# A change to a kernel

A Trainium2 kernel in Tile. Each change is traced through the code before it is run; then its result is given, and at the end why.

## The inputs

From the reference program:

~~~python
D_MODEL = 1024
BATCH = 1
SEQ = 256
DEPTH = 2
GRID_W = 64
CTX_LEN = 256
HEAD_DIM = 64
D_MIX = D_MODEL
CONV_CH = D_MIX // 4
NA_HEADS = (3 * D_MIX // 8) // HEAD_DIM
NA_DIM = NA_HEADS * HEAD_DIM
SW_HEADS = (D_MIX - CONV_CH - NA_DIM) // HEAD_DIM
SW_KV_HEADS = 2
SW_DIM = SW_HEADS * HEAD_DIM
SW_KV_DIM = SW_KV_HEADS * HEAD_DIM
CONV_WIDTH = 3
NA_WIN_R = 8
NA_WIN_C = 16
NA_QB = 16
NA_KB = NA_QB + NA_WIN_C
SW_RADIUS = 128
SW_BLOCK = 128
ROPE_THETA = 10000.0
D_FF = 2816
N_EXPERTS = 8
TOP_K = 2
D_FF_EXPERT = 3584
N_DENSE = (DEPTH + 1) // 2
N_MOE = DEPTH // 2
EPS = 1e-6
NEG_INF = -1e30
Q_SPLITS = [CONV_CH, 2 * CONV_CH, 3 * CONV_CH, 3 * CONV_CH + NA_DIM]
KV_OFF = 3 * CONV_CH + NA_DIM + SW_DIM
KV_SPLITS = [NA_DIM, 2 * NA_DIM, 2 * NA_DIM + SW_KV_DIM]
KV_WIDTH = 2 * NA_DIM + 2 * SW_KV_DIM
D_IN = KV_OFF + KV_WIDTH
kernel_name = "hybrid_ctxprefix_conv_natten_swa_moe"
_drawn_inputs = setup_inputs
def setup_inputs(seed: int = 0) -> dict:
    key = jax.random.key(seed)
    ks = iter(jax.random.split(key, 24))
    def nrm(shape, scale):
        return jax.random.normal(next(ks), shape, jnp.float32) * scale
    return {
        'x': nrm((BATCH, SEQ, D_MODEL), 1.0),
        'c': nrm((BATCH, D_MODEL), 1.0),
        'ctx': nrm((BATCH, CTX_LEN, D_MODEL), 1.0),
        'c_ctx': nrm((D_MODEL,), 1.0),
        'w_ada': nrm((DEPTH, D_MODEL, 6 * D_MODEL), 0.5 * D_MODEL ** -0.5),
        'b_ada': nrm((DEPTH, 6 * D_MODEL), 0.02),
        'g_norm1': 1.0 + nrm((DEPTH, D_MODEL), 0.02),
        'g_norm2': 1.0 + nrm((DEPTH, D_MODEL), 0.02),
        'w_in': nrm((DEPTH, D_MODEL, D_IN), D_MODEL ** -0.5),
        'conv_w': nrm((DEPTH, CONV_WIDTH, CONV_CH), CONV_WIDTH ** -0.5),
        'na_rpb': nrm((DEPTH, NA_HEADS, 2 * NA_WIN_R - 1, 2 * NA_WIN_C - 1), 0.1),
        'sw_sink': nrm((DEPTH, SW_HEADS), 0.5),
        'g_mix': 1.0 + nrm((DEPTH, D_MIX), 0.02),
        'w_out': nrm((DEPTH, D_MIX, D_MODEL), D_MIX ** -0.5),
        'ffn_w_gate': nrm((N_DENSE, D_MODEL, D_FF), D_MODEL ** -0.5),
        'ffn_w_up': nrm((N_DENSE, D_MODEL, D_FF), D_MODEL ** -0.5),
        'ffn_w_down': nrm((N_DENSE, D_FF, D_MODEL), D_FF ** -0.5),
        'w_router': nrm((N_MOE, D_MODEL, N_EXPERTS), D_MODEL ** -0.5),
        'moe_w_gate': nrm((N_MOE, N_EXPERTS, D_MODEL, D_FF_EXPERT), D_MODEL ** -0.5),
        'moe_w_up': nrm((N_MOE, N_EXPERTS, D_MODEL, D_FF_EXPERT), D_MODEL ** -0.5),
        'moe_w_down': nrm((N_MOE, N_EXPERTS, D_FF_EXPERT, D_MODEL), D_FF_EXPERT ** -0.5),
        'g_final': 1.0 + nrm((D_MODEL,), 0.02),
    }
def setup_inputs(seed=0):
    import zlib
    import numpy as np
    out = dict(_drawn_inputs(seed))
    spreads = {}
    factors = {'g_norm1': 3.727,
     'g_norm2': 3.225,
     'na_rpb': 8.0,
     'sw_sink': 8.0,
     'g_mix': 4.162,
     'g_final': 2.737}
    for name, (base, spread) in spreads.items():
        noise = np.random.default_rng([zlib.crc32(name.encode()), seed]).standard_normal(out[name].shape)
        drawn = base * np.exp(spread * noise) if base else spread * noise
        out[name] = __import__('jax').numpy.asarray(drawn.astype(out[name].dtype))
    for name, factor in factors.items():
        out[name] = (out[name] * factor).astype(out[name].dtype)
    return out
~~~

## The kernel

This version passes the check below. Parts that the changes do not touch are left out, as marked.

~~~python
from contextlib import ExitStack
import numpy as np
import concourse.bass as bass
import concourse.tile as tile
from concourse import mybir
from concourse._compat import with_exitstack
F32 = mybir.dt.float32
F32R = mybir.dt.float32r
I32 = mybir.dt.int32
AF = mybir.ActivationFunctionType
OP = mybir.AluOpType
AX = mybir.AxisListType
PSUM = bass.MemoryType.PSUM
D = 1024
KC = D // 128
SEQ = 256
NTOK = 512
# ... lines 18 to 21 left out
NE = 8
# ... lines 23 to 25 left out
SLOTS = 128
# ... lines 27 to 29 left out
WCOLS = 2048
AHEAD = 2
DMA_NS = 2900
LAG_NS = 0
_C_LAYOUT = [("ident", 128), ("sel", 8), ("tri", 128), ("iota", 128), ("tie", 64),
             ("order", 24), ("perm", 128), ("cos", 256), ("sin", 256), ("nam", 64), ("band", 512)]
# ... lines 36 to 42 stand in the diff
    i = np.arange(128)
    c["ident"] = np.eye(128)
    c["tri"] = (i[:, None] < i[None, :]).astype(np.float32)
    perm = np.zeros((128, 128))
    for m in range(128):
        if (m // 16) % 2 == 0:
# ... lines 49 to 67 left out
    c["order"] = np.broadcast_to(np.concatenate([RANK_AT, 32.0 * np.array(GROUPS), e]), (128, 24))
# ... lines 69 to 72 left out
    return np.ascontiguousarray(np.concatenate([np.asarray(c[n], np.float32) for n, _ in _C_LAYOUT], axis=1))
# ... lines 74 to 77 left out
class _Fill:
# ... lines 79 to 81 left out
        self.after = []
# ... lines 83 to 85 left out
    def step(self):
        while self.gens:
            try:
                t = next(self.gens[0])
                for x in self.after:
                    x[0] -= 1
                self.run_after(0)
                return t
            except StopIteration:
                self.gens.pop(0)
        if self.after:
            self.after.pop(0)[1]()
            return 1
        return None
# ... lines 100 to 102 left out
    def pull(self, ns):
# ... lines 104 to 107 left out
        while self.credit > 0:
            t = self.step()
# ... lines 110 to 112 left out
    def need(self, flag):
        while flag not in self.flags:
            assert self.step() is not None, flag
    def drain(self):
        while self.step() is not None:
            pass
class _Tensor:
    def __init__(self, eng):
        self.eng, self.ns = eng, 0.0
    def matmul(self, out, lhsT, rhs, **kw):
        self.ns += max(64, out.free_size()) * (4 if rhs.dtype == F32 else 1) / 2.4 / (4 if lhsT.shape[-1] == 32 else 1)
        return self.eng.matmul(out, lhsT, rhs, **kw)
    def transpose(self, out, in_, ident):
        self.ns += 107
        return self.eng.transpose(out, in_, ident)
class _Stream:
    def __init__(self, nc, units, ahead, now=None):
        self.nc, self.units, self.ahead = nc, units, ahead
        self.pools = []
        self.n_dma = self.n_conv = self.pos = 0
        self.raw, self.H, self.L, self.own = {}, {}, {}, {}
# ... lines 134 to 145 stand in the diff
            t = p[0].tile([128, WCOLS], F32, name=p[6], bufs=p[1])
            self.raw[self.n_dma] = t
            self.own[self.n_dma] = [p, None]
            self.free = max(self.free, self.now()) + DMA_NS
            self.here[self.n_dma] = self.free + LAG_NS
            for dst, src in u["dma"](t):
                self.nc.sync.dma_start(dst, src)
            self.n_dma += 1
    def conv(self, v):
        if v != self.n_conv or v >= self.n_dma:
            return False
        if self.units[v]["conv"]:
            p = min(self.pools, key=lambda p: p[5] - p[4])
# ... lines 159 to 162 left out
            self.H[v] = p[3].tile([128, WCOLS], F32R, name="wH", bufs=p[4])
            self.L[v] = p[3].tile([128, WCOLS], F32R, name="wL", bufs=p[4])
            n = self.units[v]["n"]
            w = self.units[v]["piece"]
            for i in range(0, n, w):
                self.pending.append((v, i, min(w, n - i), i + w >= n))
        self.n_conv += 1
        return True
    def tick(self):
        if not self.pending:
            self.look(self.pos - 1)
        if not self.pending:
            return
        v, i, w, last = self.pending.pop(0)
        s = slice(i, i + w)
        self.nc.scalar.activation(self.H[v][:, s], self.raw[v][:, s], AF.Copy)
        self.nc.vector.tensor_tensor(self.L[v][:, s], self.raw[v][:, s], self.H[v].bitcast(F32)[:, s],
                                     op=OP.subtract)
        if last:
            self.own[v][0][2] -= 1
            self.pump()
    def flush(self):
        while self.pending:
            self.tick()
    def get(self):
        u = self.pos
        self.pos += 1
        self.pump()
        while self.n_conv <= u:
            assert self.conv(self.n_conv)
        while any(p[0] <= u for p in self.pending):
            self.tick()
        self.look(u)
        return u
# ... lines 197 to 202 stand in the diff
    def done(self, u):
        if self.units[u]["conv"]:
            self.own[u][1][5] -= 1
        else:
            self.own[u][0][2] -= 1
        self.pump()
        self.look(u)
@with_exitstack
def tile_hybrid_moe(ctx: ExitStack, tc: tile.TileContext, I, out, dbg=None, stop=None):
# ... lines 212 to 214 left out
    def mpool(name, side=None, space=None, bufs=1):
        kw = {}
        if space is not None:
            kw["space"] = space
        if side is not None:
            kw["side"] = side
        return tc.tile_pool(name=name, bufs=bufs, **kw)
# ... lines 222 to 224 left out
    ringR = ctx.enter_context(mpool("ringR", LEFT))
# ... lines 226 to 235 left out
    def unit(f, conv=True, n=WCOLS, piece=512):
        return {"dma": f, "conv": conv, "n": n, "piece": piece}
    w_ada, w_in, w_out = I["w_ada"], I["w_in"], I["w_out"]
    def ada_unit(s, j, l=0):
        return unit(w2(w_ada[l], 6 * D, s * D + j * 256), conv=False)
    def kv_units(l):
        w = w_in[l]
        return [unit(cat(w2(w, D_IN, 1536, n=768, kc=2, k0=p * 256, width=896),
                         w2(w, D_IN, 2432, n=128, kc=2, k0=p * 256, dst0=768, width=896)), n=1792, piece=896)
                for p in range(4)]
# ... lines 246 to 260 left out
    for l, secs, at in ((0, (2, 3, 4), (0, 0, 0, 0, 0, 0, 0)), (1, (3, 4, 5), (0, 0, 0, 0, 0, 0, 0))):
# ... lines 262 to 267 left out
    def mix_units(l):
        return [w_in_unit(l, it[1]) if it[0] == "w" else ada_unit(it[2], it[3], it[1]) for it in MIX[l]]
    def wout_units(l):
        return [unit(w2(w_out[l], D, j * 256)) for j in range(4)]
    wg0, wu0, wd0 = I["ffn_w_gate"][0], I["ffn_w_up"][0], I["ffn_w_down"][0]
    FHALF = [(0, 12), (12, 10)]
    FFN = []
    ada1 = [("ada", 0, 5, j) for j in range(4)] + [("ada", 1, s_, j) for s_ in range(3) for j in range(4)]
    for hf, (f0, nf) in enumerate(FHALF):
        for j in range(nf // 2):
            FFN.append(("gu", hf, j))
            FFN += [ada1.pop(0) for _ in range(2 if hf == 0 else 1) if ada1]
        for oh in range(2):
            for a in range(0, nf, 4):
                FFN.append(("dn", hf, oh, a))
                FFN += [ada1.pop(0) for _ in range(1) if ada1]
    assert not ada1
    def ffn_units():
        us = []
        for it in FFN:
            if it[0] == "ada":
                us.append(ada_unit(it[2], it[3], it[1]))
            elif it[0] == "gu":
                f0 = FHALF[it[1]][0]
                us += [unit(w2(w, D_FF, (f0 + 2 * it[2]) * 128)) for w in (wg0, wu0)]
            else:
                _, hf, oh, a = it
                f0, nf = FHALF[hf]
                m = min(4, nf - a)
                us.append(unit(w2(wd0, D, oh * 512, n=512, kc=m, k0=(f0 + a) * 128, width=512), n=m * 512))
        return us
    mg, mu, md = I["moe_w_gate"][0], I["moe_w_up"][0], I["moe_w_down"][0]
    def w2_at(srcs, e, pitch, *a, **kw):
        size = srcs.shape[1] * srcs.shape[2]
        def f(t):
            return [(dst, bass.AP(tensor=srcs.tensor, offset=e * size + src.offset, ap=src.ap))
                    for dst, src in w2(srcs[0], pitch, *a, **kw)(t)]
        return f
    who = {0: 0}
    numi = []
    def expert(p):
        if p not in who:
            who[p] = nc.values_load(numi[0][0:1, p:p + 1], engines=[mybir.EngineType.SP], min_val=0, max_val=NE - 1)
        return who[p]
# ... lines 312 to 318 stand in the diff
                v = t.rearrange("p (k b c) -> p k b c", k=kc, b=2)
                out, e = [], expert(p)
                for b, srcs in enumerate((mg, mu)):
                    src = srcs[0][h * kc * 128:(h + 1) * kc * 128, f0:f0 + n].rearrange("(k p) c -> p k c", p=128)
# ... lines 323 to 329 stand in the diff
        prev = None
        for p in range(NE):
            for r, (f0, n) in enumerate(ROUNDS):
                if n < 1024:
                    us += [both(p, f0, n, h) for h in range(n * KC * 2 // WCOLS)]
                else:
                    kc = WCOLS // n
                    for w in (mg, mu):
                        us += [late(w, p, FE, f0, n=n, kc=kc, k0=h * kc * 128, width=n) for h in range(KC // kc)]
                if prev:
                    us += down(*prev)
                prev = (p, r)
        return us + down(*prev)
    def rest_units():
        us = []
        def down(e, b):
            if (e, b) == (NE - 1, NB - 1):
                return [unit(w2(md[e], D, h * 512, n=512, kc=4, k0=b * FB, width=512), piece=1024) for h in range(2)]
            return [unit(w2(md[e], D, 0, n=1024, kc=2, k0=b * FB + h * 256, width=1024), piece=1024)
                    for h in range(2)]
        prev = None
        for e in range(NE):
            for b in range(NB):
                for w in (mg, mu):
                    us += [unit(w2(w[e], FE, b * FB, n=512, kc=4, k0=h * 512, width=512), piece=1024)
                           for h in range(2)]
                if prev:
                    us += down(*prev)
                prev = (e, b)
        return us + down(*prev)
# ... lines 360 to 366 stand in the diff
    hx = ExitStack()
    xpool = hx.enter_context(mpool("xpool", RIGHT))
    xT = xpool.tile([128, KC, NTOK], F32, name="xT")
    hh = ExitStack()
    hpool = hh.enter_context(mpool("hpool", RIGHT))
    hH = hpool.tile([128, KC, NTOK], F32R, name="hH")
# ... lines 373 to 375 left out
    xin = bp.tile([128, 4, D], F32, name="xin")
# ... lines 377 to 382 left out
    C = {}
    o = 0
    cts = []
    for part, pl in ((_C_LAYOUT[:_C_KEEP], cst), (_C_LAYOUT[_C_KEEP:_C_MOE], None), (_C_LAYOUT[_C_MOE:-1], xpool)):
        w = sum(n for _, n in part)
        ct = pl.tile([128, w], F32, name="ct") if pl else None
        cts.append((ct, I["consts"][:, o:o + w]))
        o += w
        if not pl:
            continue
        p = 0
        for n, w in part:
# ... lines 395 to 406 left out
    ident = C["ident"]
# ... lines 408 to 439 left out
        for _ in range(3):
# ... lines 441 to 466 left out
        for i, kc in enumerate(kcs):
# ... lines 468 to 479 left out
    def halves_of(t, n):
        parts = [t[:, i, hs(v)] for i in range(n) for v in range(2)]
# ... lines 482 to 485 left out
        for kc in range(KC):
# ... lines 487 to 508 left out
        for _ in range(n):
            next(gen, None)
    def residual(l, g, items, sqa, pl):
        add = None
        for kc, ps, v in items:
# ... lines 514 to 537 left out
        raw = st.raw[u].rearrange("p (k c) -> p k c", c=256)
        for kc in range(KC):
# ... lines 540 to 552 left out
        mp = big_tile()
# ... lines 554 to 588 left out
    for kc in range(KC):
# ... lines 590 to 596 left out
    def layer_mixer(l, rb, pulls, lead):
# ... lines 598 to 674 left out
        if l == 0:
# ... lines 676 to 684 left out
            for p in range(4):
                u = st.get()
                HL = kv_views(u)
# ... lines 688 to 704 left out
        else:
# ... lines 706 to 711 left out
            us = [st.get()]
            HL = [kv_views(us[0])]
# ... lines 714 to 744 left out
            for p in (2, 3):
                u = st.get()
                HL = kv_views(u)
# ... lines 748 to 779 left out
        def prep(kind, h):
            fill.need((l, "na", h // 2) if kind == "na" else (l, "swk"))
            r, c = (h % 2, h // 2) if kind == "na" else (h, 3)
            hi, lo = rows_of(r)
# ... lines 784 to 805 left out
        def q_parts(heads, src, s, scale):
            for r, h in enumerate(heads):
                hi, lo = rows_of(r)
                act.activation(qp[h][hi, s], src[hi, :], AF.Copy, scale=scale)
            for r, h in enumerate(heads):
                hi, lo = rows_of(r)
# ... lines 812 to 874 left out
        class Grp:
# ... lines 876 to 893 left out
            def finish(self):
                cols = slice(self.half * 192, (self.half + 1) * 192)
                yt = ytok[self.kind]
                y = self.y.rearrange("p (a b d) -> p a b d", a=2, b=3)
                r = self.ri.rearrange("p (a b) -> p a b", b=3).unsqueeze(3).to_broadcast([128, 2, 3, HD])
                dve.tensor_tensor(yt[:, self.t0:self.t0 + 2, cols].rearrange("p a (b d) -> p a b d", d=HD), y, r,
                                  op=OP.mult)
                for t in (self.t0, self.t0 + 1):
                    j = (t - self.t0) * 192
                    act.activation(self.y[:, j:j + 192], yt[:, t, cols], AF.Square,
                                   accum_out=ssq[self.kind][:, self.half, t:t + 1])
# ... lines 905 to 928 left out
        def stage_a(i):
            kind, typ, h, qb, g, col, first, lastu = units_[i]
# ... lines 931 to 978 left out
        def stage_c(i):
# ... lines 980 to 983 left out
            PT = ap.tile([128, 4, 128], F32, name="PT", bufs=2)
# ... lines 985 to 992 left out
        def stage_d(i):
            kind, typ, h, qb, g, col, first, lastu = units_[i]
            PT = stt.pop(i)
# ... lines 996 to 1065 left out
                po["ps"] = [big_tile(), big_tile(), bank(5)]
# ... lines 1067 to 1110 left out
        for _ in range(4):
# ... lines 1112 to 1168 left out
        for _ in range(1 if last else 2):
# ... lines 1170 to 1175 left out
        for _ in range(1 if last else 2):
# ... lines 1177 to 1208 left out
    for n, it in enumerate(FFN):
# ... lines 1210 to 1212 left out
        elif it[0] == "gu":
            _, hf, j = it
            sg = fp.tile([128, 2, NTOK], F32, name="sg", bufs=2)
            ps = [None] * 4
            if n == 0:
                us = [st.get(), st.get()]
# ... lines 1219 to 1241 left out
        else:
            _, hf, oh, a = it
            nf = FHALF[hf][1]
# ... lines 1245 to 1274 left out
    us = [st.get(), st.get()]
    ada_second()
    def last_mm(v, oc, i):
        s, sl = hs(v), slice(oc * 128, (oc + 1) * 128)
        nf = FHALF[1][1]
# ... lines 1280 to 1284 left out
    bufs = [halves_of(fp.tile([128, 2, NTOK], F32, name="sg", bufs=2), 2), []], [None, []]
# ... lines 1286 to 1315 left out
    rp = ctx.enter_context(mpool("route", LEFT))
# ... lines 1317 to 1333 left out
    def route_sum(lgs):
        ps = RT["sum"] = s_tile()
        for kc in range(KC):
            pe.matmul(ps[:, 2 * NE:3 * NE], modT[1][:, 3, kc, 0:1].to_broadcast([128, 128]), wr[:, kc, :], start=kc == 0,
                      stop=kc == KC - 1)
        act.activation(wrB, ps[:, 2 * NE:3 * NE], AF.Copy)
        for t in range(2):
            pe.matmul(ps[:, t * NE:(t + 1) * NE], lgs[:, t * 128:(t + 1) * 128], C["sel"], start=True, stop=True)
    def route_rows():
        for t in range(2):
            for q in range(2):
                ps = bank(6 + t) if q else (bank(5), big_tile())[t]
                for c in range(4):
                    pe.transpose(ps[:, c * 128:(c + 1) * 128], xT[:, 4 * q + c, t * 128:(t + 1) * 128], ident)
                act.activation(RT["acc"][:, t, q * 512:(q + 1) * 512], ps, AF.Copy)
# ... lines 1349 to 1354 left out
    ctm = m1.tile([128, 344], F32, name="ctm")
    pool.tensor_copy(ctm, btile[:, 512:856])
    C["tri"], iota, C["tie"] = ctm[:, 0:128], ctm[:, 128:256], ctm[:, 256:320]
    rank_at, room, number = (ctm[:, 320 + i * 8:328 + i * 8] for i in range(3))
    for x in (bigx, hh, hx):
        x.close()
# ... lines 1361 to 1366 stand in the diff
    st.pump()
    main = ExitStack()
    mp = main.enter_context(mpool("moe2", LEFT))
    mpg = ctx.enter_context(mpool("mpg", space=PSUM))
    mps = main.enter_context(mpool("mpn", space=PSUM))
    scratch = mp.tile([128, 4, 2, SLOTS], F32, name="hT", bufs=2).rearrange("p a b c -> p (a b c)")
    used = [0]
    def small(*shape):
# ... lines 1375 to 1378 left out
        return x.rearrange(f"p ({' '.join(names)}) -> p {' '.join(names)}", **dict(zip(names, shape)))
    acc = RT["acc"]
    g2row = m1.tile([128, D], F32, name="g2row")
    XH = m1.tile([128, 2, D], F32R, name="XH")
    XL = m1.tile([128, 2, D], F32R, name="XL")
# ... lines 1384 to 1386 left out
    def gtile():
        return mpg.tile([128, 512], F32, name="ga", bufs=2)
    def x_part(i, low):
        t, s = i % 2, slice((i // 2) * 512, (i // 2 + 1) * 512)
        if low:
            dve.scalar_tensor_tensor(XL[:, t, s], acc[:, t, s], r[:, t:t + 1], XH.bitcast(F32)[:, t, s], op0=OP.mult,
                                     op1=OP.subtract)
        else:
            act.activation(XH[:, t, s], acc[:, t, s], AF.Copy, scale=r[:, t:t + 1])
    def route(pos, c0, n=2):
        pm = m1.tile([128, 2, 2, SLOTS], F32R, name="PM", bufs=2)
        at = iota.unsqueeze(1).to_broadcast([128, n, SLOTS])
        for t in range(2):
            dve.tensor_tensor(pm[:, t, 0:n], pos[:, t, c0:c0 + n].unsqueeze(2).to_broadcast([128, n, SLOTS]), at,
                              op=OP.is_equal)
        return pm
# ... lines 1403 to 1431 left out
    posp, gatp = (m1.tile([128, 2, NE], F32, name=n) for n in ("posp", "gatp"))
    numi.append(m1.tile([128, NE], I32, name="numi"))
    slots = m1.tile([128, NE], F32, name="slots")
    resti = m1.tile([128, 1], I32, name="resti")
    def ranking():
        key = small(NE)
# ... lines 1438 to 1441 left out
        dve.tensor_tensor(gt8, key.unsqueeze(1).to_broadcast(sq8), key.unsqueeze(2).to_broadcast(sq8), op=OP.is_gt)
        dve.tensor_tensor(eq8, key.unsqueeze(1).to_broadcast(sq8), key.unsqueeze(2).to_broadcast(sq8), op=OP.is_equal)
# ... lines 1444 to 1447 left out
        at = small(NE, NE)
        dve.tensor_tensor(at, rank.unsqueeze(1).to_broadcast(sq8), rank_at.unsqueeze(2).to_broadcast(sq8), op=OP.is_equal)
        dve.tensor_tensor(eq8, at, number.unsqueeze(1).to_broadcast(sq8), op=OP.mult)
# ... lines 1451 to 1468 left out
        dve.tensor_tensor(cnt, cnt, slots, op=OP.subtract)
# ... lines 1470 to 1477 left out
    def rows(mp, dt):
        return [mp.tile([128, D], dt, name=n) for n in ("YH", "YL")]
    def final_norm(mp, gf):
        ssf = mp.tile([128, 2, 2], F32, name="ssf")
        o = rows(mp, F32)
        for h in range(2):
            s = slice(h * 512, (h + 1) * 512)
# ... lines 1485 to 1491 left out
        r = rstd(mp, ss, 2, 1.0 / D, "fin")
        for t in range(2):
            act.activation(o[t][:, 0:512], o[t][:, 0:512], AF.Copy, scale=r[:, t:t + 1])
            dve.scalar_tensor_tensor(o[t][:, 512:D], acc[:, t, 512:D], r[:, t:t + 1], gf[:, 512:D], op0=OP.mult,
                                     op1=OP.mult)
            nc.sync.dma_start(out[0, t * 128:(t + 1) * 128, :], o[t])
    def load_gain(mp, name):
        gf = mp.tile([128, KC, SLOTS], F32, name=name, bufs=3).rearrange("p a b -> p (a b)")
        pool.dma_start(gf, bass.AP(tensor=I["g_final"].tensor, offset=I["g_final"].offset, ap=[[0, 128], [1, D]]))
        return gf
    class Jobs(list):
        def step(self):
            while self:
                try:
                    next(self[0])
                    return
                except StopIteration:
                    self.pop(0)
        def drain(self):
            while self:
                self.step()
    def placed_pass(mp, mps):
        xg, PT, PM = {}, {}, {}
        gsl = mp.tile([128, NE], F32, name="gsl")
        part = {p: i for i, ps in enumerate(PARTS) for p in ps}
        def banks(name, n):
            return [mps.tile([128, 512], F32, name=f"{name}{b}", bufs=1) for b in range((n + 1) // 2)]
# ... lines 1519 to 1525 stand in the diff
                for dd in range(2):
                    o = slice(dd * w, (dd + 1) * w)
                    for t in range(2):
                        for X in (XH, XL):
                            pe.matmul(ps[:, o], X[:, t, (d + dd) * 128:(d + dd + 1) * 128], PM[k][:, t, 0:n],
                                      start=t == 0 and X is XH, stop=t == 1 and X is XL)
                pv = ps[:, 0:2 * w].rearrange("p (d e s) -> p d e s", d=2, e=n)
                for i, p in enumerate(ps_):
# ... lines 1534 to 1540 stand in the diff
                yield
        def backs(k):
            pf, ps_ = PM[k].bitcast(F32), PARTS[k]
            w = len(ps_) * SEQ
            pt = mp.tile([128, 2, SEQ], F32R, name="PTm", bufs=2)
            ps = gtile()
            for i in range(len(ps_)):
                for t in range(2):
                    pe.transpose(ps[:, i * 256 + t * 128:i * 256 + (t + 1) * 128], pf[:, t, i, :], ident)
            act.activation(pt.rearrange("p e t -> p (e t)")[:, 0:w], ps[:, 0:w], AF.Copy)
            yield
            ps = gtile()
            for i, p in enumerate(ps_):
                PT[p] = pt[:, i]
                for t in range(2):
                    pe.matmul(ps[:, i:i + 1], pf[:, t, i, :], gatp[:, t, p:p + 1], start=t == 0, stop=t == 1)
            dve.tensor_copy(gsl[:, ps_[0]:ps_[0] + len(ps_)], ps[:, 0:len(ps_)])
            yield
        jobs = Jobs()
        dn = {}
        def finish(p):
            n = GROUPS[p]
            Y = rows(mp, F32R)
# ... lines 1564 to 1569 stand in the diff
                        dve.tensor_tensor(y[32 * g:32 * g + 32, q % 2 * 256:(q % 2 + 1) * 256], dn[p][g // 2][i, (g % 2) * 256:(g % 2 + 1) * 256],
                                          g2row[i, s], op=OP.mult)
                s = slice(h * 512, (h + 1) * 512)
                act.activation(Y[0][r, s], y[r, :], AF.Copy, scale=gsl[r, p:p + 1])
                dve.scalar_tensor_tensor(Y[1][r, s], y[r, :], gsl[r, p:p + 1], Y[0].bitcast(F32)[r, s], op0=OP.mult,
                                         op1=OP.subtract)
                yield
            for h in range(2):
                s = slice(h * 512, (h + 1) * 512)
                for t in range(2):
                    ps = gtile()
                    for i in range(2):
                        pe.matmul(ps, PT[p][r, t * 128:(t + 1) * 128], Y[i][r, s], start=i == 0, stop=i == 1)
                    dve.tensor_tensor(acc[:, t, s], ps, acc[:, t, s], op=OP.add)
                    yield
        def proj(p, r, name):
            n, wq = GROUPS[p], ROUNDS[r][1] // 4
            out = banks(name, n)
            kcs = WCOLS // (4 * wq)
            for h in range(KC // kcs):
                u = st.get()
                w = st.raw[u].rearrange("p (k c) -> p k c", c=4 * wq)
                for k in range(kcs):
                    kc = h * kcs + k
                    for g in range(n):
                        o = slice((g % 2) * wq, (g % 2 + 1) * wq)
                        for j in range(4):
                            pe.matmul(out[g // 2][32 * j:32 * j + 32, o], xg[p][:, kc, 32 * g:32 * g + 32],
# ... lines 1598 to 1606 stand in the diff
            kcs = WCOLS // (8 * wq)
            for h in range(KC // kcs):
                u = st.get()
                w = st.raw[u].rearrange("p (k b c) -> p k b c", k=kcs, b=2)
                for k in range(kcs):
                    kc = h * kcs + k
                    for g in range(n):
                        o = slice((g % 2) * 2 * wq, (g % 2 + 1) * 2 * wq)
                        for j in range(4):
                            pe.matmul(out[g // 2][32 * j:32 * j + 32, o], xg[p][:, kc, 32 * g:32 * g + 32],
# ... lines 1617 to 1628 stand in the diff
                ps = gtile()
                for g in gs:
                    for c in range(nc_):
                        i = (g % 2) * nc_ + c
                        pe.transpose(ps[:, i * 128:(i + 1) * 128], h[:, i * 128:(i + 1) * 128], ident)
                src = ps[:, 0:len(gs) * wq].rearrange("p (g c s) -> p g c s", c=nc_, s=SLOTS)
                dst = hT[:, 2 * b:2 * b + len(gs), 0:nc_, :]
                if b:
                    dve.tensor_copy(dst, src)
                else:
                    act.activation(dst, src, AF.Copy)
            return hT
# ... lines 1641 to 1646 stand in the diff
                u = st.get()
                w = st.raw[u].rearrange("p (k c) -> p k c", c=D)
                for k in range(2):
                    f = h * 2 + k
                    j, c = f // nc_, f % nc_
                    for g in range(n):
                        o = slice((g % 2) * 256, (g % 2 + 1) * 256)
                        for q in range(4):
                            pe.matmul(dn[p][g // 2][32 * q:32 * q + 32, o], hT[:, g, c, 32 * j:32 * j + 32],
# ... lines 1656 to 1661 stand in the diff
                jobs[:0] = [finish(p)]
        def hidden(p, r, gs, us):
            n, wq = GROUPS[p], ROUNDS[r][1] // 4
            out = []
            for b, u in enumerate(us):
                w = min(2, n - 2 * b) * wq
                h = mp.tile([128, 512], F32, name=f"h{b}", bufs=1)
                dve.tensor_tensor(h[:, 0:w], u[:, 0:w], gs[b][:, 0:w], op=OP.mult)
                out.append(h)
            return out
        def hidden_both(p, r, ps):
            n, wq = GROUPS[p], ROUNDS[r][1] // 4
            out = []
            for b, x in enumerate(ps):
                m = min(2, n - 2 * b)
                v = x[:, 0:m * 2 * wq].rearrange("p (g b c) -> p g b c", b=2, c=wq)
                sg = mp.tile([128, 512], F32, name=f"sg{b}", bufs=1)[:, 0:m * wq].rearrange("p (g c) -> p g c", c=wq)
                h = mp.tile([128, 512], F32, name=f"h{b}", bufs=1)
                act.activation(sg, v[:, :, 0, :], AF.Silu)
                dve.tensor_tensor(h[:, 0:m * wq].rearrange("p (g c) -> p g c", c=wq), v[:, :, 1, :], sg, op=OP.mult)
                out.append(h)
            return out
        def gated(p, r, us):
            n, wq = GROUPS[p], ROUNDS[r][1] // 4
            out = []
            for b, u in enumerate(us):
                w = min(2, n - 2 * b) * wq
                sg = mp.tile([128, 512], F32, name=f"sg{b}", bufs=1)
                act.activation(sg[:, 0:w], u[:, 0:w], AF.Silu)
                out.append(sg)
            return out
        PM[0] = pm0
        run(gather(0))
        ranking()
        def gate_row():
            for q in range(2):
                ps = gtile()
                bcast_rows(ps, modT[1][:, 5, q * 4:(q + 1) * 4, 0], 4)
                act.activation(g2row[:, q * 512:(q + 1) * 512], ps, AF.Copy)
                yield
        jobs += [gate_row(), backs(0)]
# ... lines 1703 to 1713 stand in the diff
                else:
                    gs = gated(p, r, proj(p, r, "g"))
                    hT = transp(*prev) if prev else None
                    hs_ = hidden(p, r, gs, proj(p, r, "u"))
                if prev:
                    down(prev[0], prev[1], hT)
                prev = (p, r, hs_)
        jobs.drain()
        down(prev[0], prev[1], transp(*prev))
        jobs.drain()
    placed_pass(mp, mps)
    final_norm(mp, load_gain(mp, "xg"))
    main.close()
    early.close()
    mp = ctx.enter_context(mpool("moe3", LEFT))
    mps = ctx.enter_context(mpool("mps", space=PSUM))
    def rest_pass(st, off):
        pso = mp.tile([128, 2, NE], F32, name="pso")
        dve.tensor_tensor(pso, posm, slots.unsqueeze(1).to_broadcast([128, 2, NE]), op=OP.subtract)
        if off:
            dve.tensor_scalar(pso, pso, float(-off), None, op0=OP.add)
        PM, PT, xg = {}, {}, {}
        YH = rows(mp, F32R)
        gsl = mp.tile([128, NE], F32, name="gsl")
        def gather(p):
            for e in (2 * p, 2 * p + 1):
                xg[e] = [mp.tile([128, KC, SLOTS], F32R, name=f"xg{n}", bufs=3) for n in "HL"]
            for d in range(KC):
                ps = gtile()
                for t in range(2):
                    for X in (XH, XL):
                        pe.matmul(ps[:, 0:256], X[:, t, d * 128:(d + 1) * 128], PM[p][:, t],
                                  start=t == 0 and X is XH, stop=t == 1 and X is XL)
                v = mp.tile([128, 512], F32, name="y32", bufs=2)[:, 0:256]
                dve.tensor_scalar(v, ps[:, 0:256], Amod[1][1][:, d, 0:1], modT[1][:, 3, d, 0:1], op0=OP.mult, op1=OP.add)
                for i in range(2):
                    H, L = (xg[2 * p + i][hl][:, d, :] for hl in range(2))
                    vi = v[:, i * 128:(i + 1) * 128]
                    act.activation(H, vi, AF.Copy)
                    dve.tensor_tensor(L, vi, H.bitcast(F32), op=OP.subtract)
                yield
        def backs(p):
            pf = PM[p].bitcast(F32)
            PT[p] = mp.tile([128, 2, SEQ], F32R, name="PTm", bufs=2)
            ps = gtile()
            for j in range(4):
                pe.transpose(ps[:, j * 128:(j + 1) * 128], pf[:, j % 2, j // 2, :], ident)
            act.activation(PT[p].rearrange("p e t -> p (e t)"), ps, AF.Copy)
            yield
            ps = gtile()
            for i in range(2):
                for t in range(2):
                    pe.matmul(ps[:, i:i + 1], pf[:, t, i, :], gates[:, t, 2 * p + i:2 * p + i + 1], start=t == 0,
                              stop=t == 1)
            dve.tensor_copy(gsl[:, 2 * p:2 * p + 2], ps[:, 0:2])
            yield
        PM[0] = route(pso, 0)
        jobs = [backs(0)]
# ... lines 1772 to 1787 left out
        def finish(e):
            y = [gated(e, n) for n in range(2)]
            yield
            for n in range(2):
                y_parts(y[n], n)
                yield
        def scatter(e, hs_=(0, 1)):
# ... lines 1795 to 1803 left out
        def transp(e, b, h):
            ps = mps.tile([128, 512], F32, name="tr", bufs=1)
            for c in range(4):
                pe.transpose(ps[:, c * 128:(c + 1) * 128], h[:, c * 128:(c + 1) * 128], ident)
            if (e, b) == (NE - 1, NB - 1):
                two = mp.tile([128, KC, SLOTS], F32R, name="xgH", bufs=3)
                hTH, hTL = two[:, 0:4, :], two[:, 4:8, :]
            else:
                hTH = mp.tile([128, 4, SLOTS], F32R, name="hTH", bufs=1)
                hTL = mp.tile([128, 4, SLOTS], F32R, name="hTL", bufs=1)
            act.activation(hTH.rearrange("p a b -> p (a b)"), ps, AF.Copy)
            dve.tensor_tensor(hTL.rearrange("p a b -> p (a b)"), ps, hTH.bitcast(F32).rearrange("p a b -> p (a b)"),
                              op=OP.subtract)
            return hTH, hTL
        def down(e, b, hT):
            if b == 0:
                yps[e] = [mps.tile([128, 512], F32, name=f"d{h}", bufs=1) for h in range(2)]
            for half in range(2):
                u = st.get()
                H, L = (T[u].rearrange("p (k c) -> p k c", c=1024) for T in (st.H, st.L))
# ... lines 1824 to 1834 left out
        def down_last(e, hT):
            for n in range(2):
                u = st.get()
                H, L = (T[u].rearrange("p (k c) -> p k c", c=512) for T in (st.H, st.L))
# ... lines 1839 to 1849 left out
        def proj(e, tag, lead=None, quiet=False):
# ... lines 1851 to 1853 left out
            for half in range(2):
                u = st.get()
                H, L = (T[u].rearrange("p (k c) -> p k c", c=512) for T in (st.H, st.L))
# ... lines 1857 to 1868 left out
        prev = None
        for e in range(NE):
            for b in range(NB):
                g = proj(e, "g", gather(0) if e + b == 0 else None)
                sg = mp.tile([128, 512], F32, name="sgm", bufs=1)
                act.activation(sg, g, AF.Silu)
                job()
                hT = transp(*prev) if prev else None
# ... lines 1877 to 1886 left out
                prev = (e, b, h)
# ... lines 1888 to 1895 left out
        st2.pools = [[*q[:2], 0, q[3], q[4], 0, q[6]] for q in again]
# ... lines 1897 to 1912 left out
    arrays, I = {}, {}
# ... lines 1914 to 1916 left out
        I[name] = nc.dram_tensor(f"in_{name}_dram", a.shape, mybir.dt.from_np(a.dtype), kind="ExternalInput").ap()
# ... lines 1918 to 1923 left out
~~~

## The check

Each version is built for the chip and then run in the instruction-level simulator with its race detector on. The run must end, and the outputs must be finite and agree with the reference within bounds. A version can fail by a data race, a semaphore race, a deadlock, NaN or inf, wrong values, a read of memory that it has not written, or a refusal by the build. The simulator fills memory that was never written with NaN and refuses most reads of bytes that still belong to an earlier tile. Tile gives a tile its slot at its first write; tiles of one tag take their slots in the order in which the code first writes them, while other ready work may be reordered; a deadlock over slots is found when the kernel is built.

## Change 1, to the kernel above

~~~diff
--- before.py
+++ after.py
@@ -36,7 +36,8 @@
 _C_KEEP, _C_MOE = 2, 6
 RANK_AT = (0, 4, 2, 5, 1, 6, 3, 7)
 GROUPS = (3, 2, 3, 2, 4, 2, 3, 2)
-PARTS = ((0,), (1, 2), (3, 4), (5, 6), (7,))
+PARTS = ((0,), (1, 2), (3,), (4,), (5, 6), (7,))
+SPLIT = GROUPS.index(4)
 ROUNDS = ((0, 1024), (1024, 1024), (2048, 1024), (3072, 512))
 def _constants():
     c = {}
@@ -134,12 +135,18 @@
         self.pending = []
         self.now = now or (lambda: 0.0)
         self.free, self.here = 0.0, {}
+        self.near = self.lent = None
+    def lend(self, tags, lo, hi):
+        self.lent = (tags, lo, hi)
     def add_pool(self, pool, bufs, wpool=None, wbufs=0, tag="raw"):
         self.pools.append([pool, bufs, 0, wpool, wbufs, 0, tag])
     def pump(self):
         while self.n_dma < len(self.units):
             u = self.units[self.n_dma]
-            p = min(self.pools, key=lambda p: p[2] - p[1])
+            pools = self.pools
+            if self.lent and self.n_dma >= self.lent[1] - 6 and self.n_conv < self.lent[2]:
+                pools = [p for p in pools if p[6] not in self.lent[0]]
+            p = min(pools, key=lambda p: p[2] - p[1])
             if p[2] >= p[1]:
                 return
             p[2] += 1
@@ -197,6 +204,8 @@
     def look(self, u):
         while self.n_conv < len(self.units):
             if sum(self.units[v]["conv"] for v in range(u + 1, self.n_conv)) >= self.ahead:
+                break
+            if self.near and self.units[self.n_conv]["conv"] and self.n_conv > u + self.near:
                 break
             if self.here.get(self.n_conv, float("inf")) > self.now() or not self.conv(self.n_conv):
                 break
@@ -312,7 +321,7 @@
     def moe_units():
         us = []
         def late(srcs, p, *a, **kw):
-            return unit(lambda t: w2_at(srcs, expert(p), *a, **kw)(t), conv=False)
+            return unit(lambda t: w2_at(srcs, expert(p), *a, **kw)(t), conv=p == SPLIT, piece=1024)
         def both(p, f0, n, h):
             kc = WCOLS // (2 * n)
             def f(t):
@@ -323,7 +332,7 @@
                     out.append((v[:, :, b, :], bass.AP(tensor=srcs.tensor, ap=src.ap,
                                                        offset=e * (srcs.shape[1] * srcs.shape[2]) + src.offset)))
                 return out
-            return unit(f, conv=False)
+            return unit(f, conv=p == SPLIT, piece=1024)
         def down(p, r):
             f0, n = ROUNDS[r]
             return [late(md, p, D, 0, n=1024, kc=2, k0=f0 + h * 256, width=1024) for h in range(n // 256)]
@@ -360,7 +369,9 @@
     units = []
     for p, kv in enumerate(kv_units(0)):
         units += [ada_unit(1, p), ada_unit(0, p), kv]
-    units += mix_units(0) + wout_units(0) + ffn_units() + kv_units(1) + mix_units(1) + wout_units(1) + moe_units()
+    units += mix_units(0) + wout_units(0) + ffn_units() + kv_units(1) + mix_units(1) + wout_units(1)
+    n_moe = len(units)
+    units += moe_units()
     st = _Stream(nc, units, 1, lambda: pe.ns)
     st.add_pool(ringR, 4, ringW, 2)
     fill = _Fill()
@@ -1361,6 +1372,9 @@
     again = [list(q) for q in st.pools]
     for tag in ("wH", "wL"):
         st.add_pool(ringW, 2, tag=tag)
+    both_parts = [i for i in range(n_moe, len(units)) if units[i]["conv"]]
+    st.lend(("wH", "wL"), both_parts[0], both_parts[-1] + 1)
+    st.near = 2
     early = ExitStack()
     st.add_pool(early.enter_context(mpool("ringQ", LEFT)), 3)
     st.now = lambda: float("inf")
@@ -1519,7 +1533,11 @@
         def gather(k):
             ps_, n = PARTS[k], len(PARTS[k])
             for p in ps_:
-                xg[p] = mp.tile([128, KC, SLOTS], F32, name="xg", bufs=3)
+                if p == SPLIT:
+                    xg[p] = [mp.tile([128, KC, SLOTS], F32R, name="xg", bufs=3) for _ in range(2)]
+                    whole = mp.tile([128, KC, SLOTS], F32, name="YH")
+                else:
+                    xg[p] = mp.tile([128, KC, SLOTS], F32, name="xg", bufs=3)
             w = n * SLOTS
             for d in range(0, KC, 2):
                 ps = gtile()
@@ -1534,7 +1552,13 @@
                     s = slice(0, GROUPS[p] * 32)
                     for dd in range(2):
                         a, b = Amod[1][1][:, d + dd, 0:1], modT[1][:, 3, d + dd, 0:1]
-                        if (dd if n == 1 else i) == 0:
+                        if p == SPLIT:
+                            v = whole[:, d + dd, :]
+                            H, L = (x[:, d + dd, :] for x in xg[p])
+                            dve.tensor_scalar(v, pv[:, dd, i, :], a, b, op0=OP.mult, op1=OP.add)
+                            act.activation(H, v, AF.Copy)
+                            dve.tensor_tensor(L, v, H.bitcast(F32), op=OP.subtract)
+                        elif (dd if n == 1 else i) == 0:
                             act.activation(xg[p][:, d + dd, s], pv[:, dd, i, s], AF.Identity, bias=b, scale=a)
                         else:
                             dve.tensor_scalar(xg[p][:, d + dd, s], pv[:, dd, i, s], a, b, op0=OP.mult, op1=OP.add)
@@ -1564,6 +1588,13 @@
             r = slice(0, 32 * n)
             for h in range(2):
                 y = mp.tile([128, 512], F32, name=f"sg{h}", bufs=1)
+                s = slice(h * 512, (h + 1) * 512)
+                if p == SPLIT:
+                    dve.scalar_tensor_tensor(y, dn[p][h], gsl[:, p:p + 1], g2row[:, s], op0=OP.mult, op1=OP.mult)
+                    act.activation(Y[0][:, s], y, AF.Copy)
+                    dve.tensor_tensor(Y[1][:, s], y, Y[0].bitcast(F32)[:, s], op=OP.subtract)
+                    yield
+                    continue
                 for g in range(n):
                     for q in (2 * h, 2 * h + 1):
                         i, s = slice(32 * q, 32 * q + 32), slice(q * 256, (q + 1) * 256)
@@ -1598,9 +1629,70 @@
                                       w[:, k, j * wq:(j + 1) * wq], start=kc == 0 and g % 2 == 0, stop=kc == KC - 1,
                                       skip_group_check=True)
                 st.done(u)
+                st.tick()
+                st.tick()
                 if h % 2:
                     jobs.step()
             return out
+        def parts(u, n):
+            return [T[u].rearrange("p (k c) -> p k c", c=n) for T in (st.H, st.L)]
+        def three(ps, x, c, w, s, first, final):
+            for i, (a, b) in enumerate(((0, 0), (0, 1), (1, 0))):
+                pe.matmul(ps, x[a][:, c, :], w[b][:, s[0], s[1]], start=first and i == 0, stop=final and i == 2)
+        def proj_split(p, r, name):
+            n = ROUNDS[r][1]
+            pair = n < 1024
+            out = banks(name, 4)
+            w_ = max(n, 1024)
+            for h in range(KC * w_ // WCOLS):
+                u = st.get()
+                w = parts(u, w_)
+                for k in range(WCOLS // w_):
+                    kc = h * (WCOLS // w_) + k
+                    for b in range(2):
+                        three(out[b], xg[p], kc, w, (k, slice(b * 512, (b + 1) * 512)), kc == 0, kc == KC - 1)
+                    st.tick()
+                st.done(u)
+                if h % 2:
+                    jobs.step()
+            return out
+        def hidden_split(g, u):
+            out = []
+            for b in range(len(u)):
+                sg = mp.tile([128, 512], F32, name=f"sg{b}", bufs=1)
+                h = mp.tile([128, 512], F32, name=f"h{b}", bufs=1)
+                act.activation(sg, g[b], AF.Silu)
+                out.append((h, sg))
+            return out
+        def transp_split(hs_):
+            hT = [mp.tile([128, KC, SLOTS], F32R, name="hT", bufs=2) for _ in range(2)]
+            for b, h in enumerate(hs_):
+                ps = gtile()
+                for c in range(4):
+                    pe.transpose(ps[:, c * 128:(c + 1) * 128], h[:, c * 128:(c + 1) * 128], ident)
+                pv = ps.rearrange("p (c s) -> p c s", s=SLOTS)
+                H, L = (x[:, 4 * b:4 * b + 4, :] for x in hT)
+                act.activation(H, pv, AF.Copy)
+                dve.tensor_tensor(L, pv, H.bitcast(F32), op=OP.subtract)
+            return hT
+        def down_split(p, r, hT):
+            nf = ROUNDS[r][1] // 128
+            if r == 0:
+                dn[p] = banks("d", 4)
+            for h in range(nf // 2):
+                u = st.get()
+                w = parts(u, D)
+                for k in range(2):
+                    f = h * 2 + k
+                    for b in range(2):
+                        three(dn[p][b], hT, f, w, (k, slice(b * 512, (b + 1) * 512)), r + f == 0,
+                              r == len(ROUNDS) - 1 and f == nf - 1)
+                    st.tick()
+                st.done(u)
+                if h % 2:
+                    jobs.step()
+            if r == len(ROUNDS) - 1:
+                jobs[:0] = [finish(p)]
         def proj_both(p, r):
             n, wq = GROUPS[p], ROUNDS[r][1] // 4
             out = banks("g", n)
@@ -1617,12 +1709,16 @@
                                       w[:, k, :, j * wq:(j + 1) * wq], start=kc == 0 and g % 2 == 0,
                                       stop=kc == KC - 1, skip_group_check=True)
                 st.done(u)
+                st.tick()
+                st.tick()
                 if h % 2:
                     jobs.step()
             return out
         def transp(p, r, hs_):
             n, wq = GROUPS[p], ROUNDS[r][1] // 4
             nc_ = wq // 128
+            if p == SPLIT:
+                return transp_split(hs_)
             hT = mp.tile([128, 4, 2, SLOTS], F32, name="hT", bufs=2)
             for b, h in enumerate(hs_):
                 gs = range(2 * b, min(n, 2 * b + 2))
@@ -1641,6 +1737,8 @@
         def down(p, r, hT):
             n, nf = GROUPS[p], ROUNDS[r][1] // 128
             nc_ = nf // 4
+            if p == SPLIT:
+                return down_split(p, r, hT)
             if r == 0:
                 dn[p] = banks("d", n)
             for h in range(nf // 2):
@@ -1656,6 +1754,8 @@
                                       w[:, k, q * 256:(q + 1) * 256], start=r + f == 0 and g % 2 == 0,
                                       stop=r == len(ROUNDS) - 1 and f == nf - 1, skip_group_check=True)
                 st.done(u)
+                st.tick()
+                st.tick()
                 if h % 2:
                     jobs.step()
             if r == len(ROUNDS) - 1:
@@ -1703,11 +1803,23 @@
         prev = None
         for p in range(NE):
             k = part[p] + 1
-            if p == PARTS[part[p]][-1] and k < len(PARTS):
-                PM[k] = route(posp, PARTS[k][0], len(PARTS[k]))
-                jobs += [gather(k), backs(k)]
             for r in range(len(ROUNDS)):
-                if ROUNDS[r][1] < 1024:
+                if r == 1 and p == PARTS[part[p]][-1] and k < len(PARTS):
+                    PM[k] = route(posp, PARTS[k][0], len(PARTS[k]))
+                    jobs += [gather(k), backs(k)]
+                if p == SPLIT:
+                    ps = proj_split(p, r, "g")
+                    if ROUNDS[r][1] < 1024:
+                        ps, us = ps[0:1], ps[1:2]
+                    pairs = hidden_split(ps, ps)
+                    hT = transp(*prev)
+                    if ROUNDS[r][1] >= 1024:
+                        us = proj_split(p, r, "u")
+                    hs_ = []
+                    for x, (h, sg) in zip(us, pairs):
+                        dve.tensor_tensor(h, x, sg, op=OP.mult)
+                        hs_.append(h)
+                elif ROUNDS[r][1] < 1024:
                     ps = proj_both(p, r)
                     hT = transp(*prev)
                     hs_ = hidden_both(p, r, ps)
~~~

### Trace

1. Hunks in order.
 - `PARTS` gains a part, and `SPLIT = GROUPS.index(4)` = 4.
 - `_Stream` gains `lend` and `near`; `pump` may skip the pools tagged wH/wL; `look` may break earlier.
 - `late` and `both` set `conv` for p = 4 only, with piece 1024.
 - `n_moe` marks the MoE units; `st.lend` and `st.near = 2` are set after the pools are added.
 - `gather` takes two F32R tiles of tag xg for p = 4, plus `whole` in tag YH.
 - The affine step for p = 4 writes `v`, H and L.
 - `finish` for p = 4 works on full 128x512 banks.
 - `proj`, `proj_both` and `down` add ticks. New helpers: `parts`, `three`, `proj_split`, `hidden_split`, `transp_split`, `down_split`. They touch banks g0, g1, u0, u1, d0, d1, and tags sg, h, hT, ga.
 - The main loop queues the next gather at r == 1 and branches on SPLIT.

2. `lend`. Units from `both_parts[0] - 6` on skip wH/wL as raw storage until `n_conv` reaches the last converted unit. Could `pump` be left with no pool? ringR (4) and ringQ (3) are among those that remain. `get` asserts `conv(self.n_conv)`, which needs the DMA issued; the raw slots recycle through `done` and `tick`. A raw tile in tag wH precedes H in code order, and here its readers do too. No circle appears here.

3. `near` and the ticks. `now` is infinite, so the arrival test passes for every issued DMA. `look` stops at `n_conv > u + 2`, but `get` converts directly up to `u`. `tick` with nothing pending only looks. It closes.

4. Unit shapes for p = 4. Rounds 0 to 2 have n = 1024, so w_ = 1024 and 4 units of 2 row chunks each, matching `kc = WCOLS // n` = 2. Round 3 has n = 512: `both` gives kc = 2 with b inside, so columns 0:512 are gate and 512:1024 up, again 4 units. `ps[0:1], ps[1:2]` picks them correctly. `down_split` reads nf // 2 = 4 units, or 2 in round 3, as `down` in the unit list supplies. Each output is 512 fp32, one bank. The values look consistent.

5. `finish` for p = 4: one PSUM tensor input `dn[p][h]`, a pointer scalar and `g2row` in SBUF, which is legal given the one-PSUM-input limit the Trainium skill's PSUM page sets for VectorE. `Y` is two [128, D] tiles and `whole` is also 4096 bytes per partition, in the same tag YH. `whole` is written in gather(4) during p = 3, after finish(2) and before finish(3), so the slot is passed on in order.

6. Tag xg, bufs=3. At p = 0: xg[0] plus xg[1], xg[2] makes 3. At p = 2: xg[2] plus xg[3] makes 2. At p = 3: xg[3] plus H and L of xg[4] makes 3. At p = 4 the condition `p == PARTS[part[p]][-1]` holds (part[4] = 3, PARTS[3] = (4,)), so k = 4 and gather for (5, 6) is queued at r == 1. It needs xg[5] and xg[6]; xg[3] has been released, giving one slot, while both tiles of xg[4] are read until `proj_split(4, 3, "g")`. That makes four tiles for three slots: xg[5] gets one, xg[6] waits. Does that only delay, or close a circle?

7. When does that gather run? Steps per full round: 2 in the gate projection, 2 in the up projection, 2 in the down; 1 in the down of a round 3. From r = 1 on, p = 3 has 6 + 6 + 4 = 16 steps for finish(2) (2 + 4 = 6 yields), gather (4) and backs (2), so the queue is empty by p = 4. In round 0 of p = 4, `down(3, 3, hT)` puts finish(3) in front, 6 yields. Round 1 has 2 + 2 + 2 = 6 steps: all go to finish(3). In round 2, `proj_split(4, 2, "g")` has two steps: gather d = 0 and gather d = 2.

8. Those two steps. Each takes `ps = gtile()`, tag ga, `bufs=2`. With n = 2, i = 0 goes to ACT into xg[5], and i = 1 goes to `dve.tensor_scalar(xg[p][:, d + dd, s], pv[:, dd, i, s], ...)` into xg[6]. That DVE read cannot issue without a slot for xg[6], so neither ga tile is released. Both ga slots are held.

9. Next in the code, `hT = transp(*prev)` with prev = (4, 1) calls `transp_split`, whose `ps = gtile()` is the third ga tile. First writes of a tag keep code order, so it cannot get ahead of the two gather tiles. It waits for xg[6].

10. Can the last reads of xg[4] go ahead of it by reordering? The g banks do not block: silu of round 2 frees them. But the weights do. Unit order is gate r, up r, down of the previous round, so the converted units of down(4, 1) stand before those of gate (4, 3). H and L have `bufs=p[4]` = 2 in ringW, first written in code order. The four down(4, 1) units occupy them, and their matmuls in `three(dn[p][b], hT, ...)` need hT from transp(4, 1). So gate (4, 3) has no H/L until transp(4, 1) has run.

11. The circle: transp(4, 1) waits for a ga slot; ga waits for the write to xg[6]; xg[6] waits for the release of an xg[4] tile; that release needs the gate (4, 3) matmuls; these need wH/wL slots held by down(4, 1); down(4, 1) needs transp(4, 1). Every schedule meets it, since each edge is a data edge or a same-tag order. Moving the queueing to r == 1 does not help, as xg[4] is read through round 3.

12. Remaining places. `transp_split` takes two hT tiles from bufs=2 per round: the next pair is written after the previous down has read, in program order, so it only serialises. `hidden_split` creates `h` before transp, but its slot is taken at the multiply, after transp has read the old h. Race, range and space questions give nothing firmer.

13. Ranking: the slot circle over xg, ga and wH/wL is certain and is met while the kernel is built, before any value is computed. The forecast is a deadlock.

Verdict before the run: it deadlocks (chance of passing: 4 in 100).

### Result

The version deadlocked.

~~~text
DeadlockException: Deadlock detected!
Tile xg_12212 (needed by I-12224, InstTensorScalarPtr from kernel.py::1564) is waiting for a slot of tag 'xg' (without tag= or offset=, a tile's tag is its name) of pool 'moe2' (bufs=3); all of that tag's slots are held by xg_11218, xg_11219, xg_12211.
Tile raw_12244 (needed by I-12245, InstDMACopy from kernel.py::159) is waiting for a slot of tag 'raw' (without tag= or offset=, a tile's tag is its name) of pool 'ringR' (bufs=4); all of that tag's slots are held by raw_11933, raw_11953, raw_12187, raw_12208.
If the tiles on a line above must be live at the same time, raise bufs= for their tag or give some of them another tag.
  line 2032, in kernel: with tile.TileContext(nc) as tc:
~~~

## Trying a fix

Steps 6 to 11 found this fault. In the message, xg_12212 is the tile of `xg[6]` that `dve.tensor_scalar` must write; xg_11218 and xg_11219 are the pair of `xg[4]`, and xg_12211 is `xg[5]`. The raw_12244 line is likely its consequence.

~~~diff
--- before.py
+++ after.py
@@ -1805,5 +1805,5 @@
             k = part[p] + 1
             for r in range(len(ROUNDS)):
-                if r == 1 and p == PARTS[part[p]][-1] and k < len(PARTS):
+                if r == 1 and p != SPLIT and p == PARTS[part[p]][-1] and k < len(PARTS):
                     PM[k] = route(posp, PARTS[k][0], len(PARTS[k]))
                     jobs += [gather(k), backs(k)]
@@ -1816,4 +1816,9 @@
                     if ROUNDS[r][1] >= 1024:
                         us = proj_split(p, r, "u")
+                    else:
+                        PM[k] = route(posp, PARTS[k][0], len(PARTS[k]))
+                        for _ in gather(k):
+                            pass
+                        jobs += [backs(k)]
                     hs_ = []
                     for x, (h, sg) in zip(us, pairs):
~~~

The gather of (5, 6) now stands after the last read of `xg[4]` and after `transp(4, 2)`, so its xg and ga waits point only to earlier code. It finishes before `proj(5, 0, "g")`, and `down(4, 2)` has two steps for `backs`. No tile or byte is added. The main risk is a fault hidden so far: when lending ends, raw tiles enter wH and wL behind the last converted unit, though those waits look acyclic. Chance of passing: 77 in 100.

The patched version passed the check.

The run confirms that the patched version builds and passes, though it was not run on a chip. The patch cures the fault for the check. It gives up the spreading of the (5, 6) gather's four steps, which by the job counts stood in the two `proj_split` calls of round 2 of p = 4; only `backs` stays a job. The pass does not test the reading of the raw_12244 line, or the end of lending, in isolation. No other printed gather needs more than three `xg` tiles.

## Why change 1 failed

The rule that decides the case is a stated rule of the build: a tile gets its slot at its first write, and the first writes of one tag keep code order. A write queued ahead of another tile's last read is harmless only while the slots suffice, or while that read needs nothing that the waiting write holds up.

Before the change, p = 4 had one `xg` tile. The gather for (5, 6) was queued while p = 4 was at work, and 1 + 2 = 3 tiles fitted `bufs=3`.

On a chip. The build stops while the instructions are being ordered, so no program exists and nothing reaches a chip.

The trace in hindsight. Step 6 found the shortage with its count of four tiles for three slots, and steps 8 to 11 decided that it closes a circle. The job counts of step 7 recount correctly: 16 steps against 6 + 4 + 2 in p = 3, then six for `finish(3)`.

Step 10 is false in "The four down(4, 1) units occupy them": with `bufs=2` only the first two of the four can hold H and L slots. The order argument stands, since the other two still precede the gate (4, 3) units. Smaller slips do not touch the forecast. Step 1's "set after the pools are added" holds for the wH and wL pools but not for ringQ, which is added after `st.lend` and `st.near = 2`. Step 2 ends the lending one unit early: `pump` tests `self.n_conv < self.lent[2]`, and `lent[2]` is one past the last converted unit. Step 3's "`tick` with nothing pending only looks" is false where that look queues a conversion, since the same call then converts its first piece. Step 5 misnames the call that writes `whole`: it is `gather(3)`, whose part is `(4,)`, while `gather(4)` serves `(5, 6)`.

The result settles that the `xg[6]` wait is no mere delay. Steps 8 to 11 agree with the message, but it does not print their `ga` and wH/wL links. The slot passing in steps 5 and 12 is borne out only as far as the patched version passing.

To carry over. When one item of a rotating tag is split into two tiles, recount the live tiles at each prefetch, from the first write to the old item's last read. If the sum exceeds `bufs`, check whether the waiting write holds up anything that the last read needs, such as slots of other tags.
